# Hybrid gated linear-attention and convolution layer with split-fp16 matrix products

A Trainium2 kernel in Tile, and a series of changes to it. Each change is traced through the code, then its result is given.

The input is normalised and modulated in four groups of 512 tokens, each transposed, split into fp16 high and low parts, and stored as operands of a seven-product block multiplication. A list of windows drives the rest: each window has projection units on TensorE, and `run` interleaves scan, normalisation and output steps with them, counting ticks against the positions that `merge_steps` gives. Weight pairs are loaded by DMA into tiles of tag `stage` and split by ScalarE and VectorE into operand tiles; `load_ahead`, `next_w` and `retire` decide when a pair is loaded and replaced. Each head first builds its context states, then scans its four segments in both directions, later windows handle the convolution, and the output projection follows the windows. Waits between engines follow from the code order of writes and reads, and each tag's fixed number of slots decides when a new tile may be written.

## The inputs

The reference program's inputs, by name, type and shape:

~~~text
x: float32 [1, 2048, 1024]
c: float32 [1, 1024]
ctx: float32 [1, 256, 1024]
c_ctx: float32 [1024]
norm_w: float32 [1, 1024]
w_ada: float32 [1, 1024, 3072]
b_ada: float32 [1, 3072]
w_in: float32 [1, 1024, 9216]
hg_lb_logits: float32 [2, 2, 1024]
hg_onorm_w: float32 [1, 128]
conv_w: float32 [1, 3, 1024]
w_out: float32 [1, 2048, 1024]
final_norm_w: float32 [1024]
~~~

## The kernel

This version passes the check below. Parts that the changes do not touch are left out, as marked.

~~~python
from contextlib import ExitStack
import numpy as np
import concourse.bass as bass
import concourse.tile as tile
from concourse import mybir
from concourse._compat import with_exitstack
F32 = mybir.dt.float32
F16 = mybir.dt.float16
BF16 = mybir.dt.bfloat16
I32 = mybir.dt.int32
U8 = mybir.dt.uint8
AF = mybir.ActivationFunctionType
ALU = mybir.AluOpType
PSUM = bass.MemoryType.PSUM
DRAM = bass.MemoryType.DRAM
P = 128
D = 1024
KT = D // P
SEQ = 2048
CTX = 256
NT = SEQ + CTX
GW = 512
NG = SEQ // GW
NCH = GW // P
HK = KT // 2
HW = GW // 2
HOPS = 9
VQ_AT = 3
SMALL = {"cc": 16, "bada": 16, "nw": 8, "lg": 32, "onw": 1, "cw": 24}
HEADS = 8
HG = HEADS * P
NLEV = 7
NSUB = 5
SB = 32
GRID = 64
EPS = 1e-6
Q_, V_, ZF_, ZB_, GATE_ = range(5)
EXP_UNIT = 8388608.0
PACE = {"load": 0.0, "square": 0.22, "norm": 2.51, "turn": 9.58, "late": 4.0, "c_first": 1.5,
        "c_levels": 4.27, "c_keys": 0.85, "c_states": 0.31, "values": 0.65, "begin": 1.0, "levels": 1.55, "held": 1.1,
        "level5": 2.6, "level6": 1.14, "keys": 1.0, "states": 2.0, "out": 0.53, "states2": 1.14,
        "out2": 1.0, "scale": 0.73, "turn_y": 0.54, "rstd": 0.63, "pause": 2.78}
def paced(weight, fn):
    return PACE.get(weight, weight), fn
def sub(t, off, dims):
    return bass.AP(t.tensor, t.offset + off, [list(t.ap[0])] + [list(d) for d in dims])
@with_exitstack
def hybrid_layer(ctx: ExitStack, tc, x, cx, w_ada, b_ada, w_in, w_out, fnorm_w, small_d, masks, ident_d, sel_d, out):
    nc = tc.nc
    V, S, G, PE, SY = nc.vector, nc.scalar, nc.gpsimd, nc.tensor, nc.sync
    cp = ctx.enter_context(tc.tile_pool(name="cp", bufs=1))
    sp = ctx.enter_context(tc.tile_pool(name="sp", bufs=8))
    wp = ctx.enter_context(tc.tile_pool(name="wp", bufs=4))
    rp = ctx.enter_context(tc.tile_pool(name="rp", bufs=10))
    scg = tc.tile_pool(name="scp", bufs=2, side="right")
    scp = scg.__enter__()
    hpg = tc.tile_pool(name="hp", bufs=HOPS)
    hp = hpg.__enter__()
    qpg = tc.tile_pool(name="qp", bufs=2)
    qp = qpg.__enter__()
    dp = ctx.enter_context(tc.tile_pool(name="dp", bufs=1, space=DRAM))
    pm = ctx.enter_context(tc.tile_pool(name="pm", bufs=1, space=PSUM))
    pa = ctx.enter_context(tc.tile_pool(name="pa", bufs=3, space=PSUM))
    px = ctx.enter_context(tc.tile_pool(name="px", bufs=2, space=PSUM))
    OPS = ("B11", "T1", "T2", "B21", "T3", "B22", "T4")
    ROWS = (("B11", "T3"), ("T1", "T2"), ("B21", "B22"), ("T4",))
    Hr = [{r: dp.tile([P, HK, 2, len(r), HW], F16, name=f"Hd{g}{r[0]}", tag=f"Hd{g}{r[0]}") for r in ROWS}
          for g in range(NG)]
    Hd = [{o: Hr[g][r][:, :, :, i] for r in ROWS for i, o in enumerate(r)} for g in range(NG)]
    Xd = dp.tile([P, KT, GW], F32, name="Xd", tag="Xd")
    Gd = [dp.tile([P, SEQ], F32, name=f"Gd{hd}", tag=f"Gd{hd}") for hd in range(HEADS)]
    yT = [dp.tile([P, 2 * HEADS, GW], F32, name=f"yT{g}", tag=f"yT{g}") for g in range(NG)]
    turn_bank = [0]
    def bank(i, nm):
        return pm.tile([P, 512], F32, tag=f"m{i}", name=nm)
    def pa_t(nm):
        return pa.tile([P, 512], F32, tag="pa", name=nm)
    def px_t(nm):
        return px.tile([P, 512], F32, tag="px", name=nm)
    def ring(nm):
        return rp.tile([P, GW], F32, tag="ring", name=nm)
    def q_tile(nm):
        return qp.tile([P, 2, GW], F32, tag="Q", name=nm, bufs=6)
    def f_tile(nm):
        return scp.tile([P, 2, GW], F32, tag="f", name=nm)
    def k_tile(nm):
        return scp.tile([P, 2, GW], F32, tag="K", name=nm)
    def flat(t):
        return t.rearrange("p a b -> p (a b)")
    def u_tile(nm):
        return hp.tile([P, HW], F32, tag="u", name=nm, bufs=8)
    def stage_tile(nm):
        return wp.tile([P, D], F32, tag="stage", name=nm, bufs=4)
    def hop_tile(nm):
        return hp.tile([P, HK, 2, HW], F16, tag="hop", name=nm)
    hc = scp.tile([P, 3, 2, HK, CTX], F16, name="hc", bufs=1)
    junk = cp.tile([P, D], F16, name="junk")
    def rsqrt(ss, n, inv_n, nm):
        v = sp.tile([P, 16], F32, tag="rs_v", name=f"rsv_{nm}", bufs=2)[:, :n]
        y = sp.tile([P, 16], F32, tag="rs_y", name=f"rsy_{nm}", bufs=4)[:, :n]
        a = sp.tile([P, 16], F32, tag="rs_a", name=f"rsa_{nm}", bufs=2)[:, :n]
# ... lines 102 to 109 left out
    def pow2_scale(rs, nm, keep=False, room=0, rb=None):
        ps = px_t(f"ss_{nm}")
        if rb is None:
            rb = sp.tile([P, 1], BF16, tag="rb", name=f"rb_{nm}", bufs=4)
            V.tensor_copy(rb, rs)
        PE.matmul(ps[:, :1], sub(rb, 0, [[0, P]]), rb, start=True, stop=True)
        if keep:
            st = cp.tile([P, 4], F32, name=f"sc_{nm}")
        else:
            st = sp.tile([P, 4], F32, tag="scale", name=f"sc_{nm}", bufs=12)
        sti = st.bitcast(I32)
        V.tensor_scalar(sti[:, 2:3], ps[:, :1].bitcast(I32), 24, None, ALU.logical_shift_right)
        V.tensor_scalar(sti[:, 0:1], sti[:, 2:3], -EXP_UNIT, (204.0 - room) * EXP_UNIT, ALU.mult, ALU.add)
        V.tensor_scalar(sti[:, 1:2], sti[:, 2:3], EXP_UNIT, (50.0 + room) * EXP_UNIT, ALU.mult, ALU.add)
        return st
    def split(st, src, hi, lo):
        S.activation(hi, src, AF.Copy, scale=st[:, 0:1])
        V.scalar_tensor_tensor(lo, src, st[:, 0:1], hi, ALU.mult, ALU.subtract)
    small = cp.tile([P, sum(SMALL.values())], F32, name="small")
    SY.dma_start(small, small_d)
# ... lines 130 to 137 left out
    ident = cp.tile([P, P], F32, name="ident")
    ab = cp.tile([P, 2, 2, KT], F32, name="ab")
    ada = cp.tile([P, 4, 4, 2], F32, name="ada")
    sc32 = cp.tile([P, KT, 32], F32, name="sc32")
    hsc = {}
    def cond():
        sg2 = cp.tile([P, KT, 2], F32, name="sg2")
# ... lines 145 to 147 left out
    def wa_hop(nm):
        return hp.tile([P, D], F32, tag="hop", name=nm)
    def modulate(between, vq):
        pada = pa_t("pada")
        homes = [f_tile, k_tile, f_tile, k_tile, q_tile, q_tile] + [wa_hop] * 4
        def load(k):
            wa[k] = []
            for j in range(2):
                t = homes[(2 * k + j) % len(homes)](f"wa{k}{j}")
                t = t if len(t.shape) == 3 else t.rearrange("p (a b) -> p a b", a=2)
                SY.dma_start(flat(t), w_ada[0, k * P:(k + 1) * P, j * D:(j + 1) * D])
                wa[k].append(t)
        wa = {}
        room = len(homes) // 2
        for k in range(room):
            load(k)
            if k == VQ_AT:
                vq()
        for k in range(KT):
            for j in range(4):
                PE.matmul(pada[32 * j:32 * j + 32, :], sc32[:, k, :], wa[k][j // 2][:, j % 2],
                          start=k == 0, stop=k == KT - 1)
            if k + room < KT:
                load(k + room)
            between(k)
        return pada
    def modulate_end(pada):
        ada_r = ring("ada_r")
        V.tensor_copy(ada_r[:, :HW], pada[:, :HW])
        S.activation(ada_r[:, HW:], pada[:, HW:], AF.Copy)
        ptr = pa_t("ada_t")
        turned = [PE.transpose(ptr[:, q * P:(q + 1) * P], ada_r[:, q * P:(q + 1) * P], ident) for q in range(4)]
        V.tensor_tensor(ada, ptr.rearrange("p (q j m) -> p j q m", q=4, j=4)[:, :, :, 0:2],
                        sub(bada, 0, [[4, 4], [1, 4], [0, 2]]), ALU.add)
        return turned
    def affine(m, room):
        adaf = ada.rearrange("p j q m -> p (j q) m")
        habs = cp.tile([P, 1], F32, name=f"habs{m}")
        V.scalar_tensor_tensor(ab[:, m, 0], adaf[:, KT:, m], 1.0, nw, ALU.add, ALU.mult)
        V.tensor_copy(ab[:, m, 1], adaf[:, :KT, m])
        V.tensor_reduce(habs, ab[:, m].rearrange("p a k -> p (a k)"), mybir.AxisListType.X, ALU.add,
                        apply_absolute_value=True)
        hsc[m] = pow2_scale(habs, f"h{m}", keep=True, room=room)
        V.tensor_scalar(ab[:, m], ab[:, m], hsc[m][:, 0:1], None, ALU.mult)
    def follow(marks, fn):
        if not marks:
            return fn()
        with tc.issue_after(marks[-1].ins):
            fn()
    lows, casts = {}, {}
    def norm_group(ntile, src, row0, m, nm, first_ops=None, space=q_tile, direct=None):
        n = ntile * P
        xs = []
        ssq = sp.tile([P, 16], F32, tag="ssq", name=f"ssq_{nm}", bufs=4)
        before = None if first_ops is not None else "x1" if m else f"x{row0 // GW - 1}"
        low, high = lows.setdefault(nm, []), casts.setdefault(nm, [])
        def load(i):
            xt = space(f"xt_{nm}{i}")
            xt = flat(xt) if len(xt.shape) == 3 else xt
            SY.dma_start(xt, src[0, row0 + i * P: row0 + (i + 1) * P, :])
            xs.append(xt)
        def square(i):
            follow(casts.get(before), lambda: S.activation(junk, xs[i], AF.Square, accum_out=ssq[:, i:i + 1]))
        def norm():
            follow(lows.get(before), scaled)
        def scaled():
            rstd = rsqrt(ssq[:, :ntile], ntile, 1.0 / D, nm)
            for i in range(ntile):
                if i % 2 and first_ops is None:
                    S.activation(xs[i], xs[i], AF.Copy, scale=rstd[:, i:i + 1])
                else:
# ... lines 219 to 225 left out
        def raw(k, space=pa_t):
            pt = transposed(k, space)
            raws[k] = ring(f"h32_{nm}{k}")
            if k % 2 and space is pa_t:
                V.tensor_copy(raws[k], pt)
            else:
# ... lines 232 to 244 left out
        def cast(eng, hi, src):
            if eng is G:
                G.tensor_scalar(hi, src, 1.0, 0.0, ALU.mult, ALU.add)
            else:
                high.append(S.activation(hi, src, AF.Copy))
        def store(op, k, src, eng):
# ... lines 251 to 253 left out
            else:
                hi, lo = [first_ops[k // 2][:, k % 2, i] for i in range(2)]
            cast(eng, hi, src)
            low.append(V.tensor_tensor(lo, src, hi, ALU.subtract))
        def store2(ops, k, row, eng):
            n2 = len(ops)
            if direct:
                for i, op in enumerate(ops):
# ... lines 262 to 265 left out
            pair = hp.tile([P, 2, n2, HW], F16, tag="pair", name=f"hp{ops[0]}_{nm}{k}", bufs=4)
            hi, lo = [pair[:, i].rearrange("p a b -> p (a b)") for i in range(2)]
            cast(eng, hi, row)
            low.append(V.tensor_tensor(lo, row, hi, ALU.subtract))
            g = row0 // GW
            if n2 == 2:
                SY.dma_start(Hr[g][ops][:, k], pair)
            else:
                SY.dma_start(Hd[g][ops[0]][:, k], pair[:, :, 0])
        def turn(k):
            a, b = rows(k), rows(k + HK)
            if m:
# ... lines 278 to 282 left out
                return
            if first_ops is not None:
                for kk, h32 in ((k, a), (k + HK, b)):
                    SY.dma_start(Xd[:, kk], h32)
# ... lines 287 to 294 left out
        def combine(k, a, b, whole):
            b11, b12, b21, b22 = a[:, :HW], a[:, HW:], b[:, :HW], b[:, HW:]
            t = ring(f"ht_{nm}{k}")
            t1, t2 = t[:, :HW], t[:, HW:]
            V.tensor_tensor(t1, b12, b11, ALU.subtract)
            V.tensor_tensor(t2, b22, t1, ALU.subtract)
            store2(("T1", "T2"), k, t, S)
            V.tensor_tensor(b12, b22, b12, ALU.subtract)
# ... lines 303 to 316 left out
    def finish_w(w, nm):
        w.sx = sp.tile([P, 2], F32, tag="sx", name=f"sx_{nm}", bufs=10)
        for m in range(2):
            V.tensor_tensor(w.sx[:, m:m + 1], w.st[:, 1:2], hsc[m][:, 1:2], ALU.mult)
    last_keep = []
    def behind(fn):
        follow(last_keep, fn)
    def load_pair(col0, col1, nm, own=False, a21_at=None):
        w = W()
        stage, rs = [], []
        for i, c0 in enumerate((col0, col1)):
            sg_ = wp.tile([P, KT, P], F32, tag="stage", name=f"ws_{nm}{i}", bufs=4)
# ... lines 329 to 333 left out
        def sizes(i):
            r = sp.tile([P, 1], F32, tag="rowsum", name=f"rsum_{nm}{i}", bufs=4)
            S.activation(junk.rearrange("p (k n) -> p k n", k=KT), stage[i], AF.Abs, accum_out=r)
            rs.append(r)
            if i:
                rs.append(sp.tile([P, 1], BF16, tag="rb", name=f"rb_{nm}", bufs=4))
                V.tensor_tensor(rs[2], rs[0], rs[1], ALU.add)
        def begin():
# ... lines 342 to 344 left out
            t["a"] = [pool.tile([P, KT, P], F16, tag=f"{x}{y}", name=f"w{y}a_{nm}", bufs=2 * nb) for y in ("hi", "lo")]
            t["b"] = [pool.tile([P, KT, P], F16, tag=f"{x}{y}", name=f"w{y}b_{nm}", bufs=2 * nb) for y in ("hi", "lo")]
            ee = pool.tile([P, 2, 3 * HK, P], F16, tag="ge" if own else "e", name=f"e_{nm}", bufs=nb)
            t["e"] = [ee[:, 0], ee[:, 1]]
            t["s1"] = rp.tile([P, HK, P], F32, tag="ring", name=f"s1_{nm}")
# ... lines 350 to 357 left out
        def whole():
            split(w.st, stage[0], t["a"][0], t["a"][1])
            V.tensor_tensor(a21, a11, a21, ALU.subtract)
        def part(name, src):
            return lambda: split(w.st, src(), *w.ops[name])
        def sum_a():
            V.tensor_tensor(a11, t["s1"], a11, ALU.subtract)
        def sum_b():
            V.tensor_tensor(a12, a12, a11, ALU.subtract)
# ... lines 367 to 371 left out
    def small_params():
        mx = cp.tile([P, 2, HEADS], F32, name="mx")
        ex = cp.tile([P, 2, 2, HEADS], F32, name="ex")
# ... lines 375 to 383 left out
    def more_params():
        m32 = ring("m32")
        SY.dma_start(m32[:, :NSUB * SB], masks)
        V.tensor_copy(sub(mask, 0, [[1, NSUB * SB]]), m32[:, :NSUB * SB])
    lb = cp.tile([P, 2, HEADS], F32, name="lb")
    lb1 = cp.tile([P, 2, HEADS], F32, name="lb1")
    mask = qp.tile([P, NSUB, SB], U8, name="mask", bufs=1)
    def mix(t, n, B, np_, off=0):
        return sub(t, off, [[2 * B, np_], [n + B, 2], [1, B]])
    def level_k(kf, cur, n, lev):
        B = 1 << lev
# ... lines 395 to 398 left out
    def level_q(qf, cur, n, lev):
        B = 1 << lev
# ... lines 401 to 410 left out
    def new_state(nm):
        return qp.tile([P, P], F32, tag="state", name=nm, bufs=10)
    def tot7_tile(nm):
        return qp.tile([P, 2 * NCH], F32, tag="tot7", name=nm, bufs=12)
    class Seg:
        def __init__(s, hd, tok0, n, m, nm):
            s.hd, s.tok0, s.n, s.m, s.nm = hd, tok0, n, m, nm
            s.small = n < GW
            s.f = s.K = None
# ... lines 420 to 423 left out
        def gate_end(s, i):
# ... lines 425 to 427 left out
            S.activation(s.K[:, di * n:(di + 1) * n], sl, AF.Copy, scale=-1.0, bias=1.0)
        def gate_in(s, i, ps, w):
            s.open_gates()
            S.activation(s.f[:, i * s.n:(i + 1) * s.n], ps[:, :s.n], AF.Sigmoid, scale=w.sx[:, s.m:s.m + 1])
            s.gate_end(i)
        def gates(s, w):
# ... lines 434 to 444 left out
            return lambda put: put(sl[0][:, :HW]), c12, c21, lambda put: put(sl[1][:, HW:])
        def value_in(s, ps, w):
            s.vT = ring(f"vT_{s.nm}")
            S.activation(s.vT[:, :s.n], ps[:, :s.n], AF.Copy, scale=w.sx[:, s.m:s.m + 1])
        def value_turn(s):
# ... lines 450 to 453 left out
            S.activation(s.v[:, :s.n], pv[:, :s.n], AF.Copy)
        def query_in(s, ps, w):
            s.q = ring(f"q_{s.nm}")
            S.activation(s.q, ps, AF.Copy, scale=w.sx[:, 0:1])
            s.query_end()
# ... lines 459 to 466 left out
            def c21(x_):
                S.activation(s.q[:, :HW], x_, AF.Copy, scale=w.sx[:, 0:1])
                s.query_end()
            return (lambda put: put(s.vT[:, :HW]), lambda put: put(s.vT[:, HW:]), c21,
                    lambda put: put(s.q[:, HW:]))
        def start_levels(s):
            s.tot = ring(f"tot_{s.nm}") if s.small else scp.tile([P, 2 * GW], F32, tag="tot", name=f"tot_{s.nm}",
# ... lines 474 to 480 left out
        def begin_levels(s):
            s.start_levels()
            s.mixed(0)
        def mixed(s, lev):
            B = 1 << lev
            n = s.n
            s.km = scp.tile([P, GW], F32, tag="km", name=f"km{lev}_{s.nm}", bufs=3)
            S.activation(sub(s.km, 0, [[2 * B, n // (2 * B)], [B, 2], [1, B]]), mix(s.K, n, B, n // (2 * B)), AF.Copy)
        def held(s, lev):
            B = 1 << lev
            n = s.n
            qm = scp.tile([P, GW], F32, tag="qm", name=f"qm{lev}_{s.nm}", bufs=1)
# ... lines 493 to 502 left out
        def levels(s, lev):
            n = s.n
            B = 1 << lev
# ... lines 506 to 516 left out
            if lev == 0:
                s.Ac = scp.tile([P, NCH, SB], F32, tag="Ac", name=f"Ac_{s.nm}")
# ... lines 519 to 562 left out
        def decay(s, i, ch):
            o = (1 - i) * (s.n // P) + ch
            return s.tot7[:, o:o + 1]
    class Head:
        pass
    def order(i, n):
        return list(range(n)) if i == 0 else list(range(n - 1, -1, -1))
    def context_steps(h):
        s = h.ctx
        def states():
            h.S = []
            for i in range(2):
                pt = s.outer(i)
                st = new_state(f"s0_{s.nm}{i}")
                c0, c1 = order(i, 2)
                S.activation(st, pt[:, c0 * P:(c0 + 1) * P], AF.Copy)
                V.scalar_tensor_tensor(st, st, s.decay(i, c1), pt[:, c1 * P:(c1 + 1) * P], ALU.mult, ALU.add)
                h.S.append(st)
        def first():
            s.value_turn()
            s.start_levels()
            s.level_ctx(range(0, 3))
        return [paced("c_first", first), paced("c_levels", lambda: s.level_ctx(range(3, NLEV))), paced("c_keys", s.key_turn),
                paced("c_states", states)]
    def scan_steps(h, s):
        prim = h.prim
        def states():
            pp = s.outer(prim)
            s.Ss = []
            Sp = h.S[prim]
            for ch in order(prim, NCH):
                s.Ss.append(Sp)
                Sn = new_state(f"S_{s.nm}_{ch}")
                V.scalar_tensor_tensor(Sn, Sp, s.decay(prim, ch), pp[:, ch * P:(ch + 1) * P], ALU.mult, ALU.add)
                Sp = Sn
            h.S[prim] = Sp
            psec = s.outer(1 - prim)
            s.Ts = scp.tile([P, GW], F32, tag="Tsec", name=f"Ts_{s.nm}", bufs=5)
            S.activation(s.Ts, psec, AF.Copy)
        def outp():
            po = px_t(f"o_{s.nm}")
            qo = (1 - prim) * GW
            for ch, Sp in zip(order(prim, NCH), s.Ss):
                sl = slice(ch * P, (ch + 1) * P)
                PE.matmul(po[:, sl], s.A[:, sl], s.v[:, sl], start=True, stop=False)
                PE.matmul(po[:, sl], s.qf[:, qo + ch * P: qo + (ch + 1) * P], Sp, start=False, stop=True)
            s.o = s.qf[:, qo:qo + GW]
            S.activation(s.o, po, AF.Copy)
        return ([paced("values", s.value_turn), paced("begin", s.begin_levels)]
                + [paced("levels", lambda: s.levels(0)), paced("held", lambda: s.held(1)),
                   paced("levels", lambda: s.levels(2)), paced("held", lambda: s.held(3)),
                   paced("levels", lambda: s.levels(4))]
                + [paced("level5", s.level5), paced("level6", s.level6), paced("keys", s.key_turn), paced("states", states),
                   paced("out", outp)])
    ymax = cp.tile([P, 3 * HEADS, NG], F32, name="ymax")
    def put_y(kt, g, y):
        V.tensor_reduce(ymax[:, kt, g:g + 1], y, mybir.AxisListType.X, ALU.max, apply_absolute_value=True)
        SY.dma_start(yT[g][:, kt, :], y)
    def second_steps(h, j):
# ... lines 622 to 624 left out
        def states():
            if j == 0:
                h.ssq = sp.tile([P, 16], F32, tag="ssq", name=f"ossq{h.hd}", bufs=4)
# ... lines 628 to 645 left out
    def head_rstd(h):
        h.rstd = rsqrt(h.ssq, 16, 1.0 / P, f"o{h.hd}")
# ... lines 648 to 655 left out
        def c12(put):
            put(z[0][:, HW:])
            end(0, h1)
        def c21(x_):
            S.activation(z[1][:, :HW], x_, AF.Copy, scale=w.sx[:, 0:1])
            end(1, h2)
        return lambda put: put(z[0][:, :HW]), c12, c21, lambda put: put(z[1][:, HW:])
    def y_steps(h, j):
        s = h.segs[-1 - j]
        def scale():
            s.sg = qp.tile([P, GW], F32, tag="sg", name=f"sg_{s.nm}", bufs=2)
# ... lines 667 to 684 left out
        def new(s, nm):
            return ring(f"{nm}_{s.nm}")[:, :s.n]
# ... lines 687 to 698 left out
            def c11(put):
                t["c0"] = s.new("c0")
                put(t["c0"])
# ... lines 702 to 706 left out
            def c21(x_):
                V.scalar_tensor_tensor(t["c0"], x_, w.sx[:, 0:1], t["c0"], ALU.mult, ALU.mult)
                s.conv(0, t["c0"])
            def c22(put):
                t["u1"] = s.new("u1")
                put(t["u1"])
# ... lines 713 to 728 left out
            def c12(put):
                times(1, put)
                finish(1, None, t["sg1"])
# ... lines 732 to 758 left out
        def plus(ps, r):
            return lambda dst: V.scalar_tensor_tensor(dst, ps, sx, r, ALU.mult, ALU.add)
# ... lines 761 to 776 left out
        def finish():
            prod(a, "A22", "T4", start=False)
            c21(a)
            done()
# ... lines 781 to 788 left out
    late.rs = cp.tile([P, 33], F32, name="wrs")
    C = [{}, {}]
    pools = []
    def open_pool(nm, side):
        g_ = tc.tile_pool(name=nm, bufs=1, side=side) if side else tc.tile_pool(name=nm, bufs=1)
        pools.append(g_)
        return g_.__enter__()
    def load_C(pool, tp, names):
        for o in names:
            C[tp][o] = pool.tile([P, HK, 2, GW], F16, name=f"C{tp}{o}")
            for j in range(2):
                SY.dma_start(C[tp][o][:, :, :, j * HW:(j + 1) * HW], Hd[2 * tp + j][o])
    def close_scan():
        scg.__exit__(None, None, None)
        load_C(open_pool("cr", "right"), 0, OPS[:6])
# ... lines 804 to 810 left out
    def settle(w):
        while w.rest:
            w.rest.pop(0)()
    def flush():
        while deferred:
            settle(deferred.pop(0)[1])
    def wo_scan(k):
        for j in range(2):
            half = hp.tile([P, GW], F32, tag="pair", name=f"wos{k}{j}", bufs=4)
# ... lines 820 to 826 left out
    Wd = {o: dp.tile([P, 2, KT, GW], F16, name=f"Wd{o}", tag=f"Wd{o}") for o in OPS}
    def wo_steps(k):
        t = {}
        def store(op, src):
            pair = rp.tile([P, 2, GW], F16, tag="ring", name=f"wp{op}_{k}")
            split(late.sc, src, pair[:, 0], pair[:, 1])
            SY.dma_start(Wd[op][:, :, k, :], pair)
        def one():
            for i in range(2):
                r = ext.op.tile([P, D], F32, tag="row", name=f"wo{i}_{k}", bufs=2)
# ... lines 837 to 843 left out
        def three():
            store("B22", t[2, 2])
            V.tensor_tensor(t[2, 2], t[2, 2], t[1, 2], ALU.subtract)
        def four():
            store("B21", t[2, 1])
            V.tensor_tensor(t[2, 1], t[2, 1], t[1, 1], ALU.subtract)
        return [paced(1.0, f_) for f_ in (one, two, lambda: store("T1", t["t1"]), three, lambda: store("T3", t[2, 2]),
                                          four, lambda: store("T2", t[1, 1]), lambda: store("T4", t[2, 1]))]
    def wo_home(name, hl):
        i = 2 * OPS.index(name) + hl
        return C[i // 7][OPS[i % 7]]
    def wo_at(name, hl, k):
        return wo_home(name, hl)[:, k // 2, k % 2, :]
    def load_wo(lo_, hi_):
        for i in range(lo_, hi_):
            SY.dma_start(wo_home(OPS[i // 2], i % 2).rearrange("p a k n -> p (a k) n"), Wd[OPS[i // 2]][:, i % 2])
    Gr = dp.tile([P, GW], F32, name="Gr", tag="Gr")
    def gate_sums():
        pg, wa = [], {}
        def load(k):
            wa[k] = flat(q_tile(f"wg{k}"))
            SY.dma_start(wa[k], w_ada[0, k * P:(k + 1) * P, 2 * D:])
# ... lines 866 to 882 left out
    def gate_steps():
        t = {}
        def rows():
            late.gate = ext.op.tile([P, D], F32, tag="row", name="gate_b", bufs=2)
            late.fw = ext.op.tile([P, D], F32, tag="row", name="fw", bufs=2)
# ... lines 888 to 894 left out
        def end():
            for j in range(2):
                pt = pa_t(f"gate{j}")
                PE.matmul(pt, t["sel"][:, j * P:(j + 1) * P], t["r"], start=True, stop=True)
                V.tensor_copy(late.gate[:, j * 512:(j + 1) * 512], pt)
        return [paced(0.0, rows), paced(3.0, lambda: None), paced(1.0, end)]
    ysc, osc = {}, {}
    def y_scale(g):
        ym = cp.tile([P, 1], F32, name=f"ym{g}")
        V.tensor_reduce(ym, ymax[:, :, g], mybir.AxisListType.X, ALU.max)
        ysc[g] = pow2_scale(ym, f"y{g}", keep=True, room=2)
        osc[g] = cp.tile([P, 1], F32, name=f"osc{g}")
        V.tensor_tensor(osc[g], ysc[g][:, 1:2], late.sc[:, 1:2], ALU.mult)
    def out_prep(t):
# ... lines 909 to 912 left out
        def load():
            if t % 2 == 0:
                y_scale(g)
            o0 = (t % 2) * 2 * P
            for i in ("11", "12", "21", "22"):
                if i == "12":
                    A[i] = wp.tile([P, KT, P], F32, tag="e", name=f"y{i}_{nm}", bufs=2)
                else:
                    A[i] = wp.tile([P, KT, P], F32, tag="stage", name=f"y{i}_{nm}", bufs=4)
            for i in ("11", "21", "22", "12"):
                c0, r0 = (int(i[1]) - 1) * KT, o0 + (int(i[0]) - 1) * P
                SY.dma_start(A[i], yT[g][:, c0:c0 + KT, r0:r0 + P])
        def put(name, src):
            pool, x_ = (wp, "w") if nput[0] % 6 > 1 else (ext.op, "o")
            nput[0] += 1
            ops[name] = [pool.tile([P, KT, P], F16, tag=f"{x_}{y}", name=f"{y}{name}_{nm}", bufs=4 if x_ == "w" else 2)
                         for y in ("hi", "lo")]
            split(ysc[g], src, *ops[name])
        def s1():
            V.tensor_tensor(A["21"], A["21"], A["22"], ALU.add)
            put("S1", A["21"])
        def s2():
            V.tensor_tensor(A["11"], A["21"], A["11"], ALU.subtract)
            put("S2", A["11"])
        def s3():
            V.tensor_tensor(A["21"], A["22"], A["11"], ALU.subtract)
            put("S3", A["21"])
        def s4():
            V.tensor_tensor(A["12"], A["12"], A["11"], ALU.subtract)
            put("S4", A["12"])
        def first_put():
            load()
            put("A11", A["11"])
        return [first_put, s1, s2, lambda: put("A12", A["12"]), s3, s4, lambda: put("A22", A["22"])]
    NP_ = SEQ // P // 2
    opsd, nput = {}, [0]
    out_steps = sum([out_prep(t) for t in range(NP_)], [])
    def put_next():
        if nput[0] < len(out_steps):
            out_steps[nput[0]]()
    windows = []
    heads = []
    def col(kind, hd):
        return kind * HG + hd * P
    for hd in range(HEADS):
        h = Head()
        h.hd, h.prim, h.segs = hd, hd % 2, []
        heads.append(h)
        h.ctx = Seg(hd, SEQ, CTX, 1, f"c{hd}")
        for i, g in enumerate(order(h.prim, NG)):
            s = Seg(hd, g * GW, GW, 0, f"{hd}_{g}")
            h.segs.append(s)
    def wkey(c0, c1, own=False):
        return (c0, c1, own)
    def z_key(h):
        return wkey(col(ZB_, h.hd), col(ZF_, h.hd))
    def v_key(h):
        return wkey(col(V_, h.hd), col(Q_, h.hd))
    def gate_unit(h, g):
        h1, h2 = heads[h.hd // 2 * 2], heads[h.hd // 2 * 2 + 1]
        return (wkey(col(GATE_, h1.hd), col(GATE_, h2.hd), True), "head", g, lambda w: out_gates(h1, h2, g, w))
    cv0 = 5 * HG
    stretch = [("head", hd, i) for hd in range(HEADS) for i in range(NG)]
    stretch += [("conv", 0, g) for g in range(NG)]
    stretch += [("pair", b, tp) for b in range(1, 8) for tp in range(2)]
    tail = heads[-1]
    group_of = []
    for wi, (kind, a, i) in enumerate(stretch):
        units, chain, extra = [], [], []
        if kind == "head":
            h = heads[a]
            sg_, c_ = h.segs[i], h.ctx
            g = sg_.tok0 // GW
            zk, vk = z_key(h), v_key(h)
            if wi == 0:
                units += [(zk, "plain", 1, lambda ps, w, s_=sg_: s_.gate_in(0, ps, w)),
                          (zk, "plain", 2, lambda ps, w, s_=sg_: s_.gate_in(1, ps, w)),
                          (vk, "plain", 1, sg_.value_in), (vk, "plain", 2, sg_.query_in)]
            else:
                units.append((zk, "head", g, sg_.gates))
                if i == 0 or wi == 1:
                    units += [(zk, "ctx", 1, lambda ps, w, c_=c_: c_.gate_in(0, ps, w)),
                              (zk, "ctx", 2, lambda ps, w, c_=c_: c_.gate_in(1, ps, w))]
                if wi == 1:
                    units.append((vk, "ctx", 1, c_.value_in))
                units.append((vk, "head", g, sg_.values))
                if i == 0:
                    units.append((vk, "ctx", 1, c_.value_in))
            if (i % 2 == 1) if a > 1 else (a == 0 and i > 0) or (a == 1 and i == 3):
                units.append(gate_unit(h, g))
            if i == 1 and wi > 1:
                chain += context_steps(h)
        else:
            cvx = Conv(a, [i] if kind == "conv" else [2 * i, 2 * i + 1])
            c0 = cv0 + a * P
            g = i
            units.append((wkey(c0 + 2 * 1024, c0), kind, i, cvx.first))
            units.append((wkey(c0 + 1024, c0 + 3 * 1024), kind, i, cvx.second))
        group_of.append(g if kind != "pair" else None)
        if wi > 0 and stretch[wi - 1][0] == "head":
            _, pa_h, pi = stretch[wi - 1]
            scan = scan_steps(heads[pa_h], heads[pa_h].segs[pi])
            chain += scan[:-2] + context_steps(h) + scan[-2:] if wi == 1 else scan
        prev = None
        if kind == "head" and a:
            prev = heads[a - 1]
        elif kind == "conv":
            prev = tail
        if prev is not None:
            if i == 1:
                for j in range(NG):
                    extra += second_steps(prev, j)
                extra.append(paced("rstd", lambda prev=prev: head_rstd(prev)))
            elif i == 2:
                extra += y_steps(prev, 0)
                if prev is tail:
                    extra += y_steps(prev, 1)
            elif i == 3:
                extra += y_steps(prev, 1) if prev is not tail else y_steps(prev, 3)
                extra += y_steps(prev, 2)
        older = None
        if i == 0 and a >= 2 and kind == "head":
            older = heads[a - 2]
        if i == 0 and kind == "conv":
            older = heads[-2]
        if older is not None:
            extra += y_steps(older, 3)
        if kind == "head" and a >= 6:
            n = (a - 6) * NG + i
            extra += [paced(0.2, lambda k=k: wo_scan(k)) for k in (2 * n, 2 * n + 1)]
        if kind == "pair":
            n = (a - 1) * 2 + i
            if n == 0:
                extra.append(paced(1.0, wo_scale))
            elif n < 9:
                rest = [paced(8.0, lambda: None)]
                extra += wo_steps(n - 1) + rest if i else rest + wo_steps(n - 1)
            elif n == 10:
                extra += gate_steps()
            elif n == 13:
                extra += [paced(w_, put_next) for w_ in (0.35, 0.35, 0.15, 0.15)]
        windows.append((units, chain, extra))
    uses = [u[0] for units, _, _ in windows for u in units]
    last = {wk: i for i, wk in enumerate(uses)}
    todo = [[], []]
    for wk in dict.fromkeys(uses):
        todo[wk[2]].append(wk)
    ws = {}
    ahead, loaded = [], []
    def load(own):
        wk = todo[own].pop(0)
        ws[wk] = load_pair(wk[0], wk[1], f"p{wk[0] // P}", own, extra_a21.pop(0) if extra_a21 and not own else None)
        loaded.append(ws[wk])
        return ws[wk]
    def load_ahead():
        if todo[0] and not ahead and not loaded[-2].rest:
            ahead.append(load(0))
    def next_w(own, wait=0):
        if todo[own] or (ahead and not own):
            flush()
            w = ahead.pop() if ahead and not own else load(own)
            if wait:
                w.rest.append(load_ahead)
                deferred.append([wait, w])
                load_ahead()
            else:
                settle(w)
# ... lines 1080 to 1082 left out
    taken = [0]
    ready = [0]
    for wi, g in enumerate(group_of):
        if g is not None and wi > 1 and g != group_of[wi - 1]:
            queue += [(wi, g, o) for o in OPS]
    def prefetch():
        while queue and taken[0] < freed[0] + HOPS and queue[0][1] <= ready[0]:
            wi_, g_, o = queue.pop(0)
            t = hop_tile(f"hop{wi_}{o}")
            SY.dma_start(t, Hd[g_][o])
            hop.setdefault(wi_, {})[o] = t
            taken[0] += 1
    own1 = {}
    x1_norm = norm_group(NCH, x, GW, 0, "x1", None, stage_tile, own1)
    plain = [hp.tile([P, 2, 2, GW], F16, tag="hop", name=f"hop0_{i}") for i in range(KT // 2)]
    a21_ = hop_tile("a21")
    extra_a21 = [[a21_[:, :, hl, i * P:(i + 1) * P] for hl in range(2)] for i in range(2)]
    taken[0] = HOPS
    first = norm_group(NCH, x, 0, 0, "x0", plain)
    for _, st in first[0]:
        st()
    cond()
    SY.dma_start(ident, ident_d)
    for _, st in first[1]:
        st()
    small_params()
    next_w(0)
    pada = modulate(lambda k: first[4][k]() if k < KT - 2 else None, lambda: next_w(0))
    ctx_norm = norm_group(2, cx, 0, 1, "c")
    for _, st in x1_norm[0] + ctx_norm[0]:
        st()
    turned = modulate_end(pada)
    for k in (KT - 2, KT - 1):
        follow(turned, first[4][k])
    affine(0, 7)
    for _, st in first[2]:
        st()
    follow(lows["x0"][:3], lambda: affine(1, 7))
    x_norm = [None, x1_norm] + [norm_group(NCH, x, g * GW, 0, f"x{g}", None, wa_hop if g == 2 else q_tile)
                                for g in range(2, NG)]
    for n_, o in enumerate(OPS):
        own1[o] = hop_tile(f"hop1{o}") if n_ < 4 else qp.tile([P, HK, 2, HW], F16, tag="Q", name=f"hop1{o}", bufs=6)
    hop[1] = own1
    def store_own():
        for o in OPS:
            SY.dma_start(Hd[1][o], own1[o])
    def store_first():
        for o in ("B11", "B21", "B22"):
            r, half = int(o[1]) - 1, int(o[2]) - 1
            for i in range(HK // 2):
                SY.dma_start(Hd[0][o][:, 2 * i:2 * i + 2],
                             plain[r * HK // 2 + i][:, :, :, half * HW:(half + 1) * HW])
    def set_ready(g):
        ready[0] = max(ready[0], g)
        if g == 2:
            freed[0] += NCH
        prefetch()
    def merge_steps(a, b):
        out_ = []
        for o, steps in enumerate((a, b)):
            sum_ = sum(w_ for w_, _ in steps)
            at = 0.0
            for n_, (w_, fn_) in enumerate(steps):
                out_.append((at / sum_ if sum_ else 0.0, o, n_, fn_))
                at += w_
        return [(at, fn_) for at, _, _, fn_ in sorted(out_, key=lambda e: e[:3])]
    def cost(u):
        return {"head": 7 * HK, "conv": 7 * HK, "ctx": KT, "plain": 2 * KT, "pair": 14 * HK}[u[1]]
    ui = 0
    def run(wi, units, steps):
        nonlocal ui
        total = sum(cost(u) for u in units) - (0 if units[-1][1] in ("ctx", "plain") else cost(units[-1]) // 7)
        pace = [0, 0]
        def tick(weight):
            pace[0] += weight
            for d_ in deferred:
                d_[0] -= 1
            while deferred and not deferred[0][1].rest:
                deferred.pop(0)
            if deferred and deferred[0][0] <= 0:
                deferred[0][1].rest.pop(0)()
            while not pending and pace[1] < len(steps) and steps[pace[1]][0] * total <= pace[0]:
                steps[pace[1]][1]()
                pace[1] += 1
        gw = wi
        while gw and group_of[gw] is not None and group_of[gw] == group_of[gw - 1]:
            gw -= 1
        turnover = wi + 1 < len(group_of) and group_of[wi + 1] != group_of[wi]
        for un, (wk, kind, i, fn) in enumerate(units):
            w = ws[wk]
            settle(w)
            if not hasattr(w, "sx"):
                finish_w(w, f"w{ui}")
            final = turnover and kind != "ctx" and all(u[1] == "ctx" for u in units[un + 1:])
            def retire(wk=wk, at=ui):
                if last[wk] == at:
                    next_w(wk[2], 4)
            if kind == "ctx":
                finish_unit()
                ps = bank(turn_bank[0], f"u{ui}")[:, :CTX]
# ... lines 1183 to 1191 left out
                retire()
            elif kind == "plain":
                ps = bank(turn_bank[0], f"u{ui}")
                turn_bank[0] = 1 - turn_bank[0]
                for half in range(2):
                    hs = slice(half * HW, (half + 1) * HW)
                    for k in range(KT):
                        op, kk = w.ops[f"A{i}{k // HK + 1}"], k % HK
                        r = [plain[k // 2][:, k % 2, hl, hs] for hl in range(2)]
                        PE.matmul(ps[:, hs], op[0][:, kk], r[0], start=k == 0, stop=False)
                        PE.matmul(ps[:, hs], op[0][:, kk], r[1], start=False, stop=False)
# ... lines 1203 to 1206 left out
            elif kind == "pair":
                def pair_step(o, last_unit=ui == len(uses) - 1):
                    tick(2)
                    if o and last_unit and o != OPS[6]:
                        load_wo(7 + OPS.index(o), 8 + OPS.index(o))
                seven(w.ops.get, lambda o, hl, k, i=i: C[i][o][:, k, hl, :], HK, GW, f"{ui}", pair_step,
                      w.sx[:, 0:1], ring, retire, *fn(w))
            else:
                def step(o, final=final):
                    tick(1)
                    if o and final and (wi > 1 or OPS.index(o) < 4):
                        freed[0] += 1
                        prefetch()
# ... lines 1220 to 1225 left out
        if wi == 0:
            freed[0] += 5
        if group_of[wi] is not None:
            prefetch()
    for wi, (units, chain, extra) in enumerate(windows):
        if wi < NG - 1:
            n1 = x_norm[wi + 1]
            n2 = x_norm[wi + 2] if wi + 2 < NG else None
            ready_ = [paced(0.0, lambda g=wi + 1: set_ready(g))]
            early = [paced(25.0, lambda: None)] + n1[1] + n1[2] + ready_ if wi == 0 else n1[2] + ready_
            if wi == 0:
                more_params()
                early.insert(0, paced(0.1, store_first))
                early += [paced(0.1, lambda: next_w(1, 6))]
            if wi == 1:
                store_own()
                for _, st in n1[0]:
                    st()
                taken[0] += NCH
                early = [paced(w_ / 3, fn_) for w_, fn_ in ctx_norm[1] + ctx_norm[2] + n1[1]] + early
            if n2 is not None and wi:
                early += [paced("pause", lambda: None)] + n2[0] + n2[1]
            extra = early + extra
        elif wi in (NG, NG + 1):
            extra = first[3][(wi - NG) * 2:(wi - NG) * 2 + 2] + extra
        if wi == NG - 1:
            extra = extra + gate_sums()
        if wi >= NG:
            ready[0] = NG
        run(wi, units, merge_steps(chain, extra))
        if stretch[wi] == ("conv", 0, 1):
            close_scan()
# ... lines 1258 to 1264 left out
    def out_pair(t, tick):
# ... lines 1266 to 1269 left out
        for m in range(2):
            r0 = (2 * t + m) * P
            xt.append([ext.op.tile([P, GW], F32, tag="xt", name=f"x{m}{j}_{nm}", bufs=4) for j in range(2)])
            for j in range(2):
                SY.dma_start(xt[m][j], x[0, r0:r0 + P, j * 512:(j + 1) * 512])
            ssq.append(sp.tile([P, 16], F32, tag="ssq", name=f"fssq{m}_{nm}", bufs=4))
        def add(m, j, r):
            V.tensor_tensor(xt[m][j], xt[m][j], r, ALU.add)
            S.activation(junk[:, :512], xt[m][j], AF.Square, accum_out=ssq[m][:, j:j + 1])
        def block(m, j):
            def evac(put):
# ... lines 1281 to 1283 left out
                add(m, j, r)
                if t == NP_ - 1 and (m, j) == (1, 1):
                    G.tensor_tensor(xt[m][j], xt[m][j], late.fw[:, 512:], ALU.mult)
            return evac
        def end(m):
            V.tensor_tensor(ssq[m][:, 2:3], ssq[m][:, 0:1], ssq[m][:, 1:2], ALU.add)
            rstd = rsqrt(ssq[m][:, 2:3], 1, 1.0 / D, f"f{m}_{nm}")
            for j in range(2):
                js = slice(j * 512, (j + 1) * 512)
                if t < NP_ - 1 or (m, j) == (1, 0):
                    V.scalar_tensor_tensor(xt[m][j], xt[m][j], rstd, late.fw[:, js], ALU.mult, ALU.mult)
                else:
# ... lines 1296 to 1298 left out
                r0 = (2 * t + m) * P
                (SY if j or (t == NP_ - 1 and m == 0) else S).dma_start(out[0, r0:r0 + P, js], xt[m][j])
        def c12(put):
            block(0, 1)(put)
            end(0)
# ... lines 1304 to 1310 left out
    def out_tick(o):
        if o:
            products[0] += 1
            for _ in range(2):
                if 1 < products[0] and nput[0] < products[0] + 6:
                    put_next()
    for t in range(NP_):
# ... lines 1318 to 1321 left out
_INS = ['x', 'c', 'ctx', 'c_ctx', 'norm_w', 'w_ada', 'b_ada', 'w_in', 'hg_lb_logits', 'hg_onorm_w',
        'conv_w', 'w_out', 'final_norm_w']
def _arrays(inputs):
    i_ = {n: np.asarray(inputs[n]) for n in _INS}
    cols = {"cc": np.concatenate([i_["c"].reshape(KT, P), i_["c_ctx"].reshape(KT, P)]),
            "bada": i_["b_ada"][0, :2 * D].reshape(2 * KT, P), "nw": i_["norm_w"].reshape(KT, P),
            "lg": i_["hg_lb_logits"].reshape(4 * HEADS, P), "onw": i_["hg_onorm_w"].reshape(1, P),
            "cw": i_["conv_w"].reshape(3 * 8, P)}
    a = {"in_x": i_["x"], "in_ctx": i_["ctx"], "in_w_ada": i_["w_ada"], "in_b_ada": i_["b_ada"],
         "in_w_in": i_["w_in"][0].reshape(KT, P, -1, P).transpose(2, 1, 0, 3), "in_w_out": i_["w_out"],
         "in_final_norm_w": i_["final_norm_w"], "in_small": np.concatenate([cols[n] for n in SMALL]).T}
# ... lines 1333 to 1345 left out
def kernel(**inputs):
# ... lines 1347 to 1350 left out
    args = [nc.dram_tensor(n, a.shape, mybir.dt.from_np(a.dtype), kind="ExternalInput").ap()
            for n, a in arrays.items()]
    args.append(nc.dram_tensor("out_0", (1, SEQ, D), F32, kind="ExternalOutput").ap())
# ... lines 1354 to 1358 left out
~~~

## The check

Each version is built for the chip and then run in the instruction-level simulator with its race detector on. The run must end, and the outputs must be finite and agree with the reference within bounds. A version can fail by a data race (a PSUM bank conflict among them), a semaphore race, a deadlock, NaN or inf, wrong values, a read of memory that it has not written, or a refusal by the build. The simulator fills memory that was never written with NaN and refuses most reads of bytes that still belong to an earlier tile. Tile gives a tile its slot at its first write; tiles of one tag take their slots in the order in which the code first writes them, while other ready work may be reordered; a deadlock over slots is found when the kernel is built.

## Change 1, to the kernel above

~~~diff
--- before.py
+++ after.py
@@ -199,7 +199,7 @@
         n = ntile * P
         xs = []
         ssq = sp.tile([P, 16], F32, tag="ssq", name=f"ssq_{nm}", bufs=4)
-        before = None if first_ops is not None else "x1" if m else f"x{row0 // GW - 1}"
+        before = None if first_ops is not None else "x0" if m else f"x{row0 // GW - 1}"
         low, high = lows.setdefault(nm, []), casts.setdefault(nm, [])
         def load(i):
             xt = space(f"xt_{nm}{i}")
@@ -987,20 +987,20 @@
             if wi == 0:
                 units += [(zk, "plain", 1, lambda ps, w, s_=sg_: s_.gate_in(0, ps, w)),
                           (zk, "plain", 2, lambda ps, w, s_=sg_: s_.gate_in(1, ps, w)),
-                          (vk, "plain", 1, sg_.value_in), (vk, "plain", 2, sg_.query_in)]
+                          (vk, "plain", 1, sg_.value_in), (vk, "plain", 2, sg_.query_in),
+                          (zk, "ctx", 1, lambda ps, w, c_=c_: c_.gate_in(0, ps, w)),
+                          (zk, "ctx", 2, lambda ps, w, c_=c_: c_.gate_in(1, ps, w)), (vk, "ctx", 1, c_.value_in)]
             else:
                 units.append((zk, "head", g, sg_.gates))
-                if i == 0 or wi == 1:
+                if i == 0:
                     units += [(zk, "ctx", 1, lambda ps, w, c_=c_: c_.gate_in(0, ps, w)),
                               (zk, "ctx", 2, lambda ps, w, c_=c_: c_.gate_in(1, ps, w))]
-                if wi == 1:
-                    units.append((vk, "ctx", 1, c_.value_in))
                 units.append((vk, "head", g, sg_.values))
                 if i == 0:
                     units.append((vk, "ctx", 1, c_.value_in))
             if (i % 2 == 1) if a > 1 else (a == 0 and i > 0) or (a == 1 and i == 3):
                 units.append(gate_unit(h, g))
-            if i == 1 and wi > 1:
+            if i == 1:
                 chain += context_steps(h)
         else:
             cvx = Conv(a, [i] if kind == "conv" else [2 * i, 2 * i + 1])
@@ -1011,8 +1011,7 @@
         group_of.append(g if kind != "pair" else None)
         if wi > 0 and stretch[wi - 1][0] == "head":
             _, pa_h, pi = stretch[wi - 1]
-            scan = scan_steps(heads[pa_h], heads[pa_h].segs[pi])
-            chain += scan[:-2] + context_steps(h) + scan[-2:] if wi == 1 else scan
+            chain += scan_steps(heads[pa_h], heads[pa_h].segs[pi])
         prev = None
         if kind == "head" and a:
             prev = heads[a - 1]
@@ -1109,7 +1108,7 @@
     next_w(0)
     pada = modulate(lambda k: first[4][k]() if k < KT - 2 else None, lambda: next_w(0))
     ctx_norm = norm_group(2, cx, 0, 1, "c")
-    for _, st in x1_norm[0] + ctx_norm[0]:
+    for _, st in ctx_norm[0] + x1_norm[0]:
         st()
     turned = modulate_end(pada)
     for k in (KT - 2, KT - 1):
@@ -1232,7 +1231,7 @@
             n1 = x_norm[wi + 1]
             n2 = x_norm[wi + 2] if wi + 2 < NG else None
             ready_ = [paced(0.0, lambda g=wi + 1: set_ready(g))]
-            early = [paced(25.0, lambda: None)] + n1[1] + n1[2] + ready_ if wi == 0 else n1[2] + ready_
+            early = (ctx_norm[1] + ctx_norm[2] + n1[1] if wi == 0 else []) + n1[2] + ready_
             if wi == 0:
                 more_params()
                 early.insert(0, paced(0.1, store_first))
@@ -1242,7 +1241,7 @@
                 for _, st in n1[0]:
                     st()
                 taken[0] += NCH
-                early = [paced(w_ / 3, fn_) for w_, fn_ in ctx_norm[1] + ctx_norm[2] + n1[1]] + early
+                early = n1[1] + [paced(14.0, lambda: None)] + early
             if n2 is not None and wi:
                 early += [paced("pause", lambda: None)] + n2[0] + n2[1]
             extra = early + extra
~~~

The change moves head 0's context units from window 1 to window 0, runs `ctx_norm`'s steps there before `x1_norm`'s, and puts `context_steps` ahead of the whole scan in window 1. Two things are to be checked: whether `ctx_norm` has written all of `hc` before window 0's "ctx" units read it, and whether `context_steps` sets `h.S` before `states` in `scan_steps` reads it.

`hc` is filled by `ctx_norm`'s turns over `rows(k)` and `rows(k + HK)`. Window 0's list now runs `store_first`, `ctx_norm[1] + ctx_norm[2]`, `n1[1]`, then `n1[2]`. Four "plain" units cost 16 each and three "ctx" units 8 each, and nothing is subtracted after a final "ctx" unit, so `total` is 88. By the `PACE` weights 0.22, 2.51 and 9.58 the list weighs about 83. The last context turn begins at about 31.8 of that, near tick 34, and the first "ctx" unit follows 64 plain ticks. The writes of `hc` precede the reads in code order, and the tracked dependency makes the matmuls wait.

In window 1, `chain += context_steps(h)` stands above the append of `scan_steps`. `merge_steps` sorts by `(at, o, n_)`, and `at` never falls within one list, so the chain keeps its order: the context's `states` is entry 3, the scan's is entry 14. Both act on `heads[0]`, and window 0's three units made the context's gates and value. `h.S` exists when `Sp = h.S[prim]` runs.

Verdict: it passes the check.

Result: the version passed the check.

## Change 2, on top of change 1

~~~diff
--- before.py
+++ after.py
@@ -1064,7 +1064,7 @@
         loaded.append(ws[wk])
         return ws[wk]
     def load_ahead():
-        if todo[0] and not ahead and not loaded[-2].rest:
+        if todo[0] and not ahead and not loaded[-2].rest and ready[0] >= NG - 1:
             ahead.append(load(0))
     def next_w(own, wait=0):
         if todo[own] or (ahead and not own):
@@ -1117,7 +1117,7 @@
     for _, st in first[2]:
         st()
     follow(lows["x0"][:3], lambda: affine(1, 7))
-    x_norm = [None, x1_norm] + [norm_group(NCH, x, g * GW, 0, f"x{g}", None, wa_hop if g == 2 else q_tile)
+    x_norm = [None, x1_norm] + [norm_group(NCH, x, g * GW, 0, f"x{g}", None, wa_hop if g == 2 else stage_tile)
                                 for g in range(2, NG)]
     for n_, o in enumerate(OPS):
         own1[o] = hop_tile(f"hop1{o}") if n_ < 4 else qp.tile([P, HK, 2, HW], F16, tag="Q", name=f"hop1{o}", bufs=6)
@@ -1135,6 +1135,8 @@
         ready[0] = max(ready[0], g)
         if g == 2:
             freed[0] += NCH
+        if g == NG - 1:
+            load_ahead()
         prefetch()
     def merge_steps(a, b):
         out_ = []
@@ -1241,9 +1243,10 @@
                 for _, st in n1[0]:
                     st()
                 taken[0] += NCH
-                early = n1[1] + [paced(14.0, lambda: None)] + early
-            if n2 is not None and wi:
-                early += [paced("pause", lambda: None)] + n2[0] + n2[1]
+                x3 = [st for _, st in n2[0]]
+                t2 = n1[2]
+                early = (n1[1] + [paced(14.0, lambda: None)] + t2[:2] + [paced(0.0, x3[0]), paced(0.0, x3[1])] + t2[2:3]
+                         + [paced(0.0, x3[2]), paced(0.0, x3[3])] + t2[3:] + ready_ + n2[1])
             extra = early + extra
         elif wi in (NG, NG + 1):
             extra = first[3][(wi - NG) * 2:(wi - NG) * 2 + 2] + extra
~~~

The change loads `x3` into `stage` tiles between `x2`'s turns, and holds `load_ahead` back until `set_ready(NG - 1)`, which now calls it. Two things are to be checked: whether `x3`'s four `stage` tiles each get a slot whose earlier readers do not wait on `x3`, and whether the held-back `load_ahead` still supplies each weight pair before `ws[wk]` is used.

Tag `stage` has 4 slots. Its first writes run: head 0's two pairs 4, `x1` 4, the own gate pair 2 from `next_w(1, 6)`, then `x3` 4. No other pair comes between, because `ready[0]` is below 3 both at that call and when the gate pair is settled in window 1. `x3`'s tiles therefore take slots freed by `x1` and the gate pair. `x1`'s readers are its squares, norm and turns in window 0. The gate pair's readers are all in the code before window 1's gate unit, while `x3`'s first `ring` tile comes with its turns in window 2. None of these readers waits on `x3`.

`set_ready(NG - 1)` stands behind `x3`'s turns in window 2. There `ready[0]` is 3 and `loaded[-2]`, head 0's `v_key` pair, has an empty `rest`, so head 1's `z_key` pair is loaded; its first use is window 4. Its two `stage` tiles wait only for `x3`'s turns. Later, `retire` at each pair's last use calls `next_w(wk[2], 4)`, which pops `ahead` or calls `load(own)` while keys remain, so every key enters `ws` before its use.

Verdict: it passes the check.

Result: the version passed the check.

## Change 3, on top of change 2

~~~diff
--- before.py
+++ after.py
@@ -1135,8 +1135,6 @@
         ready[0] = max(ready[0], g)
         if g == 2:
             freed[0] += NCH
-        if g == NG - 1:
-            load_ahead()
         prefetch()
     def merge_steps(a, b):
         out_ = []
~~~

The change removes the `load_ahead()` call that `set_ready` makes once group `NG - 1` is ready, and keeps the `ready[0] >= NG - 1` condition inside `load_ahead`. Two things are to be checked: whether `next_w` loads every weight pair before a unit indexes `ws` when `ahead` is empty, and whether the `stage` tiles of a pair loaded that late get slots without a circular wait.

Only `next_w` now reaches `load_ahead`, directly and through `w.rest.append(load_ahead)`. For the gate pair both calls fall where `ready[0]` is below 3, so `ahead` is empty when head 0's `z_key` pair has its last use in window 3. There `retire` calls `next_w(0, 4)`. `todo[0]` is not empty, so `load(own)` enters head 1's `z_key` pair in `ws`. Then `ready[0]` is 3 and `loaded[-2]`, the gate pair, has an empty `rest`, so head 1's `v_key` pair goes into `ahead`. Both are first used in window 4. Every later retirement again supplies a pair while any remains, in order of first use.

In `stage`, with 4 slots, these two pairs' four tiles follow `x3`'s four. `x3`'s last readers are its turns, the `n1[2]` of window 2, which read no weight of head 1. The new pairs' splits wait for head 0's products to finish with their operand tiles. Those products read group 3, stored by the same turns. Each wait points back to earlier code, so no circle forms.

Verdict: it passes the check.

Result: the version passed the check.

## Change 4, on top of change 2

~~~diff
--- before.py
+++ after.py
@@ -1064,7 +1064,7 @@
         loaded.append(ws[wk])
         return ws[wk]
     def load_ahead():
-        if todo[0] and not ahead and not loaded[-2].rest and ready[0] >= NG - 1:
+        if todo[0] and not ahead and not loaded[-2].rest:
             ahead.append(load(0))
     def next_w(own, wait=0):
         if todo[own] or (ahead and not own):
~~~

The change drops the `ready[0] >= NG - 1` condition from `load_ahead`, so a weight pair may be loaded as soon as `loaded[-2].rest` is empty. Two things are to be checked: whether a pair put in `ahead` releases its `stage` slots without waiting on work behind `x3`'s four `stage` tiles, and whether `load_ahead` called again from `set_ready` leaves at most one pair in `ahead`.

Tag `stage` has 4 slots. At the end of window 0, `next_w(1, 6)` loads the gate pair and calls `load_ahead`. `loaded[-2]` is head 0's `v_key` pair, already settled, so head 1's `z_key` pair enters `ahead`. The tag's order is then gate pair 2, this pair 2, `x3` 4. After the gate pair is released, this pair and `x3`'s first two tiles fill the 4 slots, and `x3`'s third load waits.

`x3`'s first two are read again by `scaled`, after `rsqrt(ssq[:, :ntile], ...)` over four squares, and the third square needs the waiting tile. The pair's readers sit in `rest` until `retire` in window 3. There `begin` takes `t["s1"]` from tag `ring`, which `sum_a` reads, and `x3`'s `h32` tiles of window 2, of the same tag, must be written first, from scaled tiles. The circle closes.

`not ahead` stops the call in `set_ready` from adding a second pair. One pair is enough: no `stage` slot can be freed, and the build deadlocks.

Verdict: it deadlocks.

Result: the version deadlocked.

~~~text
DeadlockException: Deadlock detected!
Tile xt_x32_1669 (needed by I-1670, InstDMACopy from kernel.py::207) is waiting for a slot of tag 'stage' of pool 'wp' (bufs=4); all of that tag's slots are held by ws_p250_1037, ws_p251_1039, xt_x30_1556, xt_x31_1558.
Tile km3_0_1_2128 (needed by I-2129, InstActivation from kernel.py::488) is waiting for a slot of tag 'km' of pool 'scp' (bufs=3); all of that tag's slots are held by km0_0_1_1951, km1_0_1_2001, km2_0_1_2039.
Tile tot_0_2_2614 (needed by I-2671, InstTensorTensor from kernel.py::409) is waiting for a slot of tag 'tot' of pool 'scp' (bufs=1); all of that tag's slots are held by tot_0_1_1949.
Tile sa_12_2348 (needed by I-2349, InstMatmult from kernel.py::751) is waiting for a slot of tag 'm0' of pool 'pm' (bufs=1); all of that tag's slots are held by sc_11_2286.
[cut]
~~~

## Change 5, on top of change 2

~~~diff
--- before.py
+++ after.py
@@ -1117,7 +1117,7 @@
     for _, st in first[2]:
         st()
     follow(lows["x0"][:3], lambda: affine(1, 7))
-    x_norm = [None, x1_norm] + [norm_group(NCH, x, g * GW, 0, f"x{g}", None, wa_hop if g == 2 else stage_tile)
+    x_norm = [None, x1_norm] + [norm_group(NCH, x, g * GW, 0, f"x{g}", None, wa_hop if g == 2 else q_tile)
                                 for g in range(2, NG)]
     for n_, o in enumerate(OPS):
         own1[o] = hop_tile(f"hop1{o}") if n_ < 4 else qp.tile([P, HK, 2, HW], F16, tag="Q", name=f"hop1{o}", bufs=6)
~~~

The change loads `x3` into `Q` tiles through `q_tile` instead of `stage` tiles, with its loads still placed between `x2`'s turns in window 1. Two things are to be checked: whether the six `Q` slots serve `x3`'s four tiles beside the three `own1` tiles that window 1 reads, and whether `x3`'s squares and norm wait on no release that itself waits for them.

Tag `Q` has 6 slots. The printed lines write it first in this order: `x0`'s four tiles, four `w_ada` tiles (k = 2 and 7 of `modulate`), `ctx_norm`'s two, the `own1` tiles for "T3", "B22" and "T4", then `x3`'s four. The first ten are free once `x0`'s transposes, `modulate`'s matmuls and window 0's context turns are done. At most three of `x3` fit beside the three `own1` tiles, so at least `x3`'s fourth waits for an `own1` tile. Those are read by `store_own`'s DMA, coded before window 1's `run`, and by window 1's three head units through `hop[1]`. None reads `x3`.

`x3`'s squares write `ssq` and `junk`, and its norm needs all four squares, so both may wait for the gate unit of window 1. They stand near tick 75 of 80, past the 56 ticks of two head units and the gate pair's `settle(w)`, so that pair's `sizes` writes `junk` earlier. `x3`'s first `ring` tile belongs to window 2's turns, so the gate unit's `ring` tiles are not behind it. The wait runs one way and ends.

Verdict: it passes the check.

Result: the version passed the check.
